# Window attention: key layout of the score tile and the matching value matmuls

A Trainium2 kernel in Tile, reviewed for correctness before it was run.

## The reference

~~~python
import jax, jax.numpy as jnp
from jax import lax
import numpy as np
D_MODEL = 1024
BATCH = 1
SEQ = 1024
DEPTH = 2
DEC_BATCH = 1
DEC_SEQ = 32
PAST_LEN = 256
CHUNK = 64
N_A_LAYERS = DEPTH // 2
N_B_LAYERS = DEPTH - N_A_LAYERS
A_EXPAND = 128
A_HEADS = D_MODEL // A_EXPAND
A_DK = A_EXPAND
A_DV = D_MODEL // A_HEADS
B_HEAD_DIM = 64
B_Q_HEADS = D_MODEL // B_HEAD_DIM
B_KV_HEADS = 4
B_GROUP = B_Q_HEADS // B_KV_HEADS
WINDOW = 128
WIN_CHUNKS = WINDOW // CHUNK
D_FF = -(-8 * D_MODEL // (3 * 256)) * 256
ROPE_THETA = 10000.0
NORM_EPS = 1e-6
kernel_name = "hgrn2_yoco_swa_sink_stream_step"
F32 = jnp.float32
def rms_norm(x, w):
    xf = x.astype(F32)
    y = xf * lax.rsqrt(jnp.mean(xf * xf, axis=-1, keepdims=True) + NORM_EPS)
    return (y * w.astype(F32)).astype(x.dtype)
def rope(x, pos):
    half = x.shape[-1] // 2
    inv = ROPE_THETA ** (-jnp.arange(half, dtype=F32) / half)
    ang = pos.astype(F32)[:, None] * inv[None, :]
    cos = jnp.cos(ang)[:, None, :]
    sin = jnp.sin(ang)[:, None, :]
    xf = x.astype(F32)
    x1, x2 = xf[..., :half], xf[..., half:]
    return jnp.concatenate([x1 * cos - x2 * sin, x2 * cos + x1 * sin], axis=-1).astype(x.dtype)
def hgrn2_block(S, blk):
    q, k, v, lf = blk
    L = q.shape[1]
    b = jnp.cumsum(lf, axis=1)
    o_inter = jnp.einsum('blhk,bhkv->blhv', q * jnp.exp(b), S)
    causal = jnp.tril(jnp.ones((L, L), dtype=bool))
    e = b[:, :, None] - b[:, None, :]
    decay = jnp.exp(jnp.where(causal[None, :, :, None, None], e, -jnp.inf))
    scores = jnp.einsum('btshk,bshk->bhts', decay * q[:, :, None], k)
    o_intra = jnp.einsum('bhts,bshv->bthv', scores, v)
    b_last = b[:, -1]
    S_new = jnp.exp(b_last)[..., None] * S + jnp.einsum(
        'bshk,bshv->bhkv', k * jnp.exp(b_last[:, None] - b), v)
    return S_new, o_inter + o_intra
def hgrn2_scan(q, k, v, lf, S0, block_len):
    B, T = q.shape[:2]
    n = T // block_len
    def split(a):
        return a.reshape(B, n, block_len, *a.shape[2:]).swapaxes(0, 1)
    S, o = lax.scan(hgrn2_block, S0, (split(q), split(k), split(v), split(lf)))
    o = o.swapaxes(0, 1).reshape(B, T, A_HEADS, A_DV)
    return o, S
def hgrn2_mixer(h, w_in, lb, g_norm, w_out, S0, block_len):
    B, T, _ = h.shape
    q, f, i, g = jnp.split(h @ w_in, 4, axis=-1)
    lbf = lb.astype(F32)
    forget = lbf + (1.0 - lbf) * jax.nn.sigmoid(f.astype(F32))
    lf = jnp.log(forget)
    inp = 1.0 - forget
    shp = (B, T, A_HEADS, A_DK)
    o, S = hgrn2_scan(jax.nn.silu(q.astype(F32)).reshape(shp), inp.reshape(shp),
                      i.astype(F32).reshape(B, T, A_HEADS, A_DV), lf.reshape(shp),
                      S0.astype(F32), block_len)
    o = rms_norm(o, g_norm) * jax.nn.silu(g.astype(F32)).reshape(B, T, A_HEADS, A_DV)
    return o.reshape(B, T, D_MODEL).astype(h.dtype) @ w_out, S
def sink_attention(q, k, v, sinks, valid):
    s = jnp.einsum('bnqkgd,bnskd->bnkgqs', q.astype(F32), k.astype(F32)) * (B_HEAD_DIM ** -0.5)
    s = jnp.where(valid[None, :, None, None, None, :], s, -jnp.inf)
    sink = sinks.astype(F32).reshape(1, 1, B_KV_HEADS, B_GROUP, 1, 1)
    m = jnp.maximum(jnp.max(s, axis=-1, keepdims=True), sink)
    p = jnp.exp(s - m)
    denom = jnp.sum(p, axis=-1, keepdims=True) + jnp.exp(sink - m)
    return jnp.einsum('bnkgqs,bnskd->bnqkgd', p / denom, v.astype(F32))
def window_attention_prompt(q, k, v, sinks):
    B, T = q.shape[:2]
    n = T // CHUNK
    qb = q.reshape(B, n, CHUNK, B_KV_HEADS, B_GROUP, B_HEAD_DIM)
    def band(a):
        ap = jnp.pad(a, ((0, 0), (WIN_CHUNKS * CHUNK, 0), (0, 0), (0, 0)))
        ap = ap.reshape(B, n + WIN_CHUNKS, CHUNK, B_KV_HEADS, B_HEAD_DIM)
        return jnp.concatenate([ap[:, j:j + n] for j in range(WIN_CHUNKS + 1)], axis=2)
    key_pos = (jnp.arange(n)[:, None] - WIN_CHUNKS) * CHUNK + jnp.arange((WIN_CHUNKS + 1) * CHUNK)[None, :]
    o = sink_attention(qb, band(k), band(v), sinks, key_pos >= 0)
    return o.reshape(B, T, B_Q_HEADS * B_HEAD_DIM)
def window_attention_sample(q, k_all, v_all, sinks):
    B, T = q.shape[:2]
    Lk = k_all.shape[1]
    o = sink_attention(q.reshape(B, 1, T, B_KV_HEADS, B_GROUP, B_HEAD_DIM),
                       k_all[:, None], v_all[:, None], sinks, jnp.ones((1, Lk), dtype=bool))
    return o.reshape(B, T, B_Q_HEADS * B_HEAD_DIM)
def run_trunk(x, pos, hgrn_state, cache_k, cache_v, block_len,
              norm_mix_pre, norm_mix_post, norm_ffn_pre, norm_ffn_post, w_ffn_in, w_ffn_out,
              w_a_in, a_lower_bound, a_out_norm, w_a_out, kv_norm, w_kv, w_b_q, b_sinks, w_b_out):
    B, T, _ = x.shape
    lower = jnp.cumsum(jax.nn.softmax(a_lower_bound.astype(F32), axis=0), axis=0)
    new_states = []
    k_attn = v_attn = None
    for layer in range(DEPTH):
        h = rms_norm(x, norm_mix_pre[layer])
        if layer < N_A_LAYERS:
            mix, S = hgrn2_mixer(h, w_a_in[layer], lower[layer], a_out_norm[layer], w_a_out[layer],
                                 hgrn_state[layer], block_len)
            new_states.append(S.astype(x.dtype))
        else:
            if layer == N_A_LAYERS:
                k, v = jnp.split(rms_norm(x, kv_norm) @ w_kv, 2, axis=-1)
                k = rope(k.reshape(B, T, B_KV_HEADS, B_HEAD_DIM), pos)
                v = v.reshape(B, T, B_KV_HEADS, B_HEAD_DIM)
                if cache_k is None:
                    k_attn, v_attn = k, v
                else:
                    k_attn = jnp.concatenate([cache_k.astype(k.dtype), k], axis=1)
                    v_attn = jnp.concatenate([cache_v.astype(v.dtype), v], axis=1)
            j = layer - N_A_LAYERS
            q = rope((h @ w_b_q[j]).reshape(B, T, B_Q_HEADS, B_HEAD_DIM), pos)
            if cache_k is None:
                o = window_attention_prompt(q, k_attn, v_attn, b_sinks[j])
            else:
                o = window_attention_sample(q, k_attn, v_attn, b_sinks[j])
            mix = o.astype(x.dtype) @ w_b_out[j]
        x = x + rms_norm(mix, norm_mix_post[layer])
        hf = rms_norm(x, norm_ffn_pre[layer])
        a, b = jnp.split(hf @ w_ffn_in[layer], 2, axis=-1)
        x = x + rms_norm((jax.nn.silu(a) * b) @ w_ffn_out[layer], norm_ffn_post[layer])
    return x, jnp.stack(new_states), k_attn[:, -WINDOW:], v_attn[:, -WINDOW:]
def setup_inputs(seed: int = 0) -> dict:
    key = jax.random.key(seed)
    ks = jax.random.split(key, 24)
    nrm = jax.random.normal
    D = D_MODEL
    QW = B_Q_HEADS * B_HEAD_DIM
    KVW = B_KV_HEADS * B_HEAD_DIM
    return {
        "x_prompt": nrm(ks[0], (BATCH, SEQ, D), F32),
        "x_sample": nrm(ks[1], (DEC_BATCH, DEC_SEQ, D), F32),
        "state_hgrn": 0.5 * nrm(ks[2], (N_A_LAYERS, DEC_BATCH, A_HEADS, A_DK, A_DV), F32),
        "cache_k": nrm(ks[3], (DEC_BATCH, WINDOW, B_KV_HEADS, B_HEAD_DIM), F32),
        "cache_v": nrm(ks[4], (DEC_BATCH, WINDOW, B_KV_HEADS, B_HEAD_DIM), F32),
        "norm_mix_pre": 1.0 + 0.05 * nrm(ks[5], (DEPTH, D), F32),
        "norm_mix_post": 1.0 + 0.05 * nrm(ks[6], (DEPTH, D), F32),
        "norm_ffn_pre": 1.0 + 0.05 * nrm(ks[7], (DEPTH, D), F32),
        "norm_ffn_post": 1.0 + 0.05 * nrm(ks[8], (DEPTH, D), F32),
        "w_ffn_in": nrm(ks[9], (DEPTH, D, 2 * D_FF), F32) * D ** -0.5,
        "w_ffn_out": nrm(ks[10], (DEPTH, D_FF, D), F32) * D_FF ** -0.5,
        "w_a_in": nrm(ks[11], (N_A_LAYERS, D, 4 * D), F32) * D ** -0.5,
        "a_lower_bound": 0.1 * nrm(ks[12], (DEPTH, D), F32),
        "a_out_norm": 1.0 + 0.05 * nrm(ks[13], (N_A_LAYERS, A_HEADS, A_DV), F32),
        "w_a_out": nrm(ks[14], (N_A_LAYERS, D, D), F32) * D ** -0.5,
        "kv_norm": 1.0 + 0.05 * nrm(ks[15], (D,), F32),
        "w_kv": nrm(ks[16], (D, 2 * KVW), F32) * D ** -0.5,
        "w_b_q": nrm(ks[17], (N_B_LAYERS, D, QW), F32) * D ** -0.5,
        "b_sinks": 0.5 * nrm(ks[18], (N_B_LAYERS, B_Q_HEADS), F32),
        "w_b_out": nrm(ks[19], (N_B_LAYERS, QW, D), F32) * QW ** -0.5,
    }
def reference(x_prompt, x_sample, state_hgrn, cache_k, cache_v,
              norm_mix_pre, norm_mix_post, norm_ffn_pre, norm_ffn_post, w_ffn_in, w_ffn_out,
              w_a_in, a_lower_bound, a_out_norm, w_a_out, kv_norm, w_kv, w_b_q, b_sinks, w_b_out):
    weights = (norm_mix_pre, norm_mix_post, norm_ffn_pre, norm_ffn_post, w_ffn_in, w_ffn_out,
               w_a_in, a_lower_bound, a_out_norm, w_a_out, kv_norm, w_kv, w_b_q, b_sinks, w_b_out)
    Bp, Tp, _ = x_prompt.shape
    Ts = x_sample.shape[1]
    pos_prompt = jnp.arange(Tp)
    pos_sample = PAST_LEN + jnp.arange(Ts)
    zero_state = jnp.zeros((N_A_LAYERS, Bp, A_HEADS, A_DK, A_DV), x_prompt.dtype)
    y_prompt, st_p, k_p, v_p = run_trunk(x_prompt, pos_prompt, zero_state, None, None, CHUNK, *weights)
    y_sample, st_s, k_s, v_s = run_trunk(x_sample, pos_sample, state_hgrn, cache_k, cache_v, Ts, *weights)
    return (y_prompt, y_sample, st_p, st_s, k_p, v_p, k_s, v_s)
_drawn_inputs = setup_inputs
def setup_inputs(seed=0):
    import zlib
    import numpy as np
    out = dict(_drawn_inputs(seed))
    spreads = {}
    factors = {'b_sinks': 8.0}
    for name, (base, spread) in spreads.items():
        noise = np.random.default_rng([zlib.crc32(name.encode()), seed]).standard_normal(out[name].shape)
        drawn = base * np.exp(spread * noise) if base else spread * noise
        out[name] = __import__('jax').numpy.asarray(drawn.astype(out[name].dtype))
    for name, factor in factors.items():
        out[name] = (out[name] * factor).astype(out[name].dtype)
    return out
~~~

## The kernel before

This version passed the check below.

Parts that the change does not touch are left out, as marked.

~~~python
import numpy as np
from contextlib import ExitStack, nullcontext
import concourse.bass as bass
import concourse.bacc as bacc
import concourse.tile as tile
from concourse import bass_utils, mybir
F32 = mybir.dt.float32
F32R = mybir.dt.float32r
BF16 = mybir.dt.bfloat16
I32 = mybir.dt.int32
U8 = mybir.dt.uint8
AF = mybir.ActivationFunctionType
ALU = mybir.AluOpType
AX = mybir.AxisListType
PSUM = bass.MemoryType.PSUM
D = 1024
KT = 8
NP = 1024
NS = 32
NT = NP + NS
BL = [(0, 384), (384, 384), (768, 288)]
NB = 3
EPS = 1e-6
NF = 22
FBLK = [2, 8, 4, 8]
NSTD = 4
NEG = -1.0e38
PV = {n: 8 * i for i, n in enumerate(
# ... lines 29 to 48 left out
def build(nc, tc, I, O):
    ctx = ExitStack()
    mult, add, sub, mn = ALU.mult, ALU.add, ALU.subtract, ALU.min
    cp = ctx.enter_context(tc.tile_pool(name="cp", bufs=1))
    xp = ctx.enter_context(tc.tile_pool(name="xp", bufs=1))
    tp = ctx.enter_context(tc.tile_pool(name="tp", bufs=1))
    pm = ctx.enter_context(tc.tile_pool(name="pm", bufs=4, space=PSUM))
    wp = ctx.enter_context(tc.tile_pool(name="wp", bufs=1))
    def pool(name, side="left"):
        p = tc.tile_pool(name=name, bufs=1, reuse_waits="tile", side=side)
# ... lines 59 to 61 left out
    def tt(tag, bufs):
        return tp.tile([128, 384], F32, tag=tag, name=tag, bufs=bufs)
    def mmps():
        return pm.tile([128, 512], F32, tag="mm", name="mm")
    def tmp(bufs=4):
        return tp.tile([128, 384], F32, tag="tmp", name="tmp", bufs=bufs)
    def wunit(src, scale=None, pieces=1, raw=False):
        st = wp.tile([128, 1024], F32, tag="wst", name="wst", bufs=2)
# ... lines 70 to 72 left out
        wh = wp.tile([128, 1024], F32R, tag="wh", name="wh", bufs=4)
        wl = wp.tile([128, 1024], F32R, tag="wl", name="wl", bufs=4)
# ... lines 75 to 93 left out
    ident = cp.tile([128, 128], F32, name="ident")
    pv = cp.tile([128, 96], F32, name="pv")
    nc.sync.dma_start(pv, I["pv"])
    ones = cp.tile([128, 128], F32, name="ones")
# ... lines 98 to 101 left out
    last_mm = [None]
    def mm_fm(ps, W, units, col, ah, al, nk=4, width=256, k_off=0):
        n = len(units) * nk * 3
        i = 0
# ... lines 106 to 137 left out
    def newacc(b):
        return tt("acc", 3)
    def sq_acc(acc, W, src, first):
        if first:
            nc.scalar.activation(acc[:, :W], src, AF.Square)
# ... lines 143 to 165 left out
    def newx(b):
        W = BL[b][1]
        xh = xp.tile([128, KT, W], F32R, tag=f"xh{b}", name=f"xh{b}")
        xl = xp.tile([128, KT, W], F32R, tag=f"xl{b}", name=f"xl{b}")
        return xh, xl
    def put_x(b, k, src, xs, wname):
        W = BL[b][1]
# ... lines 173 to 179 left out
    def postnorm(b, mix, acc, w2, xold, wnext, spill, yout, done, more=None, full=None):
        W = BL[b][1]
# ... lines 182 to 212 left out
        if yout is None:
# ... lines 214 to 216 left out
            rb = cp.tile([128, W], F32, tag=f"rb{b}", name=f"rb{b}")
# ... lines 218 to 233 left out
    def ffn(L, nx, post1, post, wmix, v1, w2, xold, wnext, spill, yout, res):
        tpc, tsp = pool(f"ft{L}")
        fps = tc.tile_pool(name=f"fp{L}", bufs=1, space=PSUM, reuse_waits="tile")
# ... lines 237 to 239 left out
        def fin_half(j, b, half):
            if j not in wu:
                wu[j] = wpair(f"wfi{L}", j)
            W = BL[b][1]
# ... lines 244 to 247 left out
        def fin_ev(j, b, pa, pb):
            W = BL[b][1]
# ... lines 250 to 262 left out
        ts_ = [[tsp.tile([128, 4, 384], F32R, name=f"t{i}{p}") for p in "hl"] for i in (1, 2, 3)]
# ... lines 264 to 319 left out
        def prep(j):
# ... lines 321 to 324 left out
            def put(x, y, op):
                r = sp.tile([128, 4, 128], F32, tag="sr", name="sr", bufs=3)
                h = sp.tile([128, 4, 128], F32R, tag="sh", name="sh", bufs=7)
                l = sp.tile([128, 4, 128], F32R, tag="sl", name="sl", bufs=7)
# ... lines 329 to 337 left out
            return out
        def mm_7(ps, w, x, start=True):
            for k in range(4):
                (wh, wl), (xh, xl) = w(k), x(k)
# ... lines 342 to 344 left out
        def fin_7(j, with2):
            S = prep(j)
# ... lines 347 to 355 left out
            def ut():
                return sp.tile([128, 384], F32, tag="u", name="u", bufs=6)
# ... lines 358 to 362 left out
            c11 = fpp.tile([128, 512], F32, tag="c11", name="c11", bufs=2)
# ... lines 364 to 367 left out
            u2, u3, u4, u7 = ut(), ut(), ut(), ut()
            tt_(u2, p6, p1, add)
            if with2:
                pa = fin_half(j, 2, 0)
# ... lines 372 to 376 left out
            if with2:
                fin_ev(j, 2, pa, fin_half(j, 2, 1))
            mm_7(c11, A(1, 0), B(0, 1), start=False)
            ta = tmp()
            nc.scalar.activation(ta, c11[:, :384], AF.Silu)
# ... lines 382 to 397 left out
        mix = mp.tile([128, KT, NT], F32, tag="mix", name="mix")
        G = {}
        def gload(fi, b):
# ... lines 401 to 403 left out
            else:
                h, l = [gp.tile([128, 4, W], F32R, tag=f"g{p}{b}", name=f"g{p}{b}") for p in "hl"]
            G[fi, b] = h, l
            for i in range(0, f, 2):
                hs, ls = h[:, i:i + 2, :], l[:, i:i + 2, :]
                nc.sync.dma_start(ls.bitcast(F32), gd[b][:, base + i:base + i + 2, :])
                nc.scalar.copy(hs, ls.bitcast(F32))
                nc.vector.tensor_tensor(ls, ls.bitcast(F32), hs.bitcast(F32), sub)
        def fmul(ps, fi, b, unit, m, start, stop):
            f, W = FBLK[fi], BL[b][1]
# ... lines 414 to 416 left out
            for q in range(f):
                h, l = [t[:, q * w + m * 128:q * w + m * 128 + 128] for t in (wh, wl)]
                for i, (a, c) in enumerate(((h, gh), (h, gl), (l, gh))):
                    last_mm[0] = nc.tensor.matmul(ps[:, :W], a, c[:, q, :], start=start and q == i == 0,
                                                  stop=stop and q == f - 1 and i == 2, skip_group_check=True)
        def wfo(fi, u):
            return wunit(I[f"wfo{L}"][sum(FBLK[:fi]) + u])
        def dst(k, b):
            c0, W = BL[b]
            return mix[:, k, c0:c0 + W]
        accs, ts = {}, {}
        def step(b):
            if b not in ts:
                c0, W = BL[b]
                def done(*r):
                    res[b] = r
                ts[b] = postnorm(b, mix[:, :, c0:c0 + W], accs[b], w2, xold[b], wnext,
                                 None if spill is None else spill[b], None if yout is None else yout[b], done,
                                 lambda: mp.tile([128, 384], F32, tag="xo", name="xo", bufs=3))
            next(ts[b], None)
# ... lines 437 to 444 left out
        for k in range(KT):
            for b in range(NB):
                ps = mmps()
                fmul(ps, 0, b, w0[k // 4], k % 4, True, True)
                nc.scalar.copy(dst(k, b), ps[:, :BL[b][1]])
        for b in range(NB):
            gload(2, b)
        for ks in ([0], [1], [2], [3], [4], [5], [6, 7]):
            un = [wfo(1, k) for k in ks]
            for b in range(NB):
                for k, unit in zip(ks, un):
                    ps = mmps()
                    fmul(ps, 1, b, unit, 0, True, True)
                    nc.vector.tensor_tensor(dst(k, b), dst(k, b), ps[:, :BL[b][1]], add)
        steps = {1: (0, 2, 1, 1, 1, 1, 1, 1), 2: (0, 2, 1, 1, 1, 1, 0, 1)}
# ... lines 460 to 466 left out
        def units():
            while seq and len(ready) < 3:
                ready.append(wfo(*seq.pop(0)))
            if not seq and len(ready) == 1 and yout is None:
                wahead("wk", 0, scale="kv")
            return ready.pop(0)
        for b in range(NB):
            W = BL[b][1]
            pss, un = {}, {}
            accs[b] = newacc(b)
            def first(k):
                if k % 2 == 0:
                    un[0] = units()
                pss[k] = mmps()
                fmul(pss[k], 2, b, un[0], k % 2, True, False)
            for k in range(4 if b == 0 else 0):
                first(k)
            for k in range(KT):
                if k not in pss:
                    first(k)
                fmul(pss[k], 3, b, units(), 0, False, True)
                if k == 1 and b + 1 < NB:
                    gload(3, b + 1)
                d = dst(k, b)
# ... lines 491 to 495 left out
        close(gpc)
        if yout is None:
            yield
            step(1)
# ... lines 500 to 515 left out
    V, KE = nc.vector, nc.gpsimd
    xs, rts, rbs = [None] * NB, [None] * NB, [None] * NB
    lb = cp.tile([128, 8], F32, name="lb")
    oml = cp.tile([128, 8], F32, name="oml")
    l0, l1 = pv[:, PV["lb0"]:PV["lb0"] + 8], pv[:, PV["lb1"]:PV["lb1"] + 8]
    mx = cp.tile([128, 8], F32, name="mx")
    e0 = cp.tile([128, 8], F32, name="e0")
    e1 = cp.tile([128, 8], F32, name="e1")
    V.tensor_tensor(mx, l0, l1, ALU.max)
    V.tensor_tensor(e0, l0, mx, sub)
    V.tensor_tensor(e1, l1, mx, sub)
    nc.scalar.activation(e0, e0, AF.Exp)
    nc.scalar.activation(e1, e1, AF.Exp)
    V.tensor_tensor(e1, e0, e1, add)
    V.reciprocal(e1, e1)
# ... lines 531 to 539 left out
    def outproj(b, arr, pre, w2, xold, wnext, spill, ahead=None):
        W = BL[b][1]
        oh, ol = os[b]
        mix = mbt[b] = mbs[b].tile([128, KT, 384], F32, tag=mtag(b), name="mixb", bufs=1)
        acc = newacc(b)
        for k in range(KT):
            if k % 2 == 0:
                units = wpair(arr, k // 2, scale=pre)
                if ahead and k < KT - 2:
                    wahead(arr, k // 2 + 1, scale=pre)
                elif ahead:
                    wahead(*ahead)
            ps = mmps()
# ... lines 553 to 560 left out
    def run(g):
        for _ in g or ():
            pass
    def go(g, n=1):
        for _ in range(n):
            next(g, None)
    with tc.tile_pool(name="hp", bufs=1) as hp, \
            tc.tile_pool(name="hps", bufs=1, space=PSUM) as hps:
        def ht(tag, bufs=2):
            return hp.tile([128, 384], F32, tag=tag, name=tag, bufs=bufs)
        def xload(b, mid=None):
            W = BL[b][1]
            xs[b] = newx(b)
            acc = newacc(b)
            if b < 2:
                xa = mb.tile([128, KT, 384], F32, tag="mixb", name="mixb", bufs=1)
            for k in range(KT):
                if k == 4 and mid is not None:
                    mid()
                if b < 2:
# ... lines 581 to 589 left out
            rb = rbs[b] = cp.tile([128, W], F32, tag=f"rb{b}", name=f"rb{b}")
            rnorm(acc, rb, W, hps.tile([128, 512], F32, tag="po", name="po", bufs=1) if b == 0 else None)
            yield
            r = rts[b] = cp.tile([128, 3], F32, tag=f"rt{b}", name=f"rt{b}")
            rcol(rb, W, r, hps.tile([128, 512], F32, tag="hs", name="hs", bufs=1) if b == 0 else None)
# ... lines 595 to 597 left out
        msk = hp.tile([128, 224], U8, name="msk")
# ... lines 599 to 601 left out
        NAT = 2
        ats = [hp.tile([128, 3, 128], F32, name=f"at{i}") for i in range(NAT)]
        at32s = [hp.tile([128, 3, 32], F32, name=f"at32_{i}") for i in range(NAT)]
        for t in ats + at32s:
            nc.gpsimd.memset(t, 0.0)
        at_i = [0]
        vts, o_raw, ssq, r_o = {}, {}, {}, {}
        state = [None] * 8
        def vproj(p, b, ahead=0):
            units = wpair("wi", p)
            W = BL[b][1]
            vt = vts[p, b] = hp.tile([128, 3, 256], F32, tag="vt", name="vt", bufs=2)
            pss = []
            for jl in range(3):
# ... lines 616 to 620 left out
                if jl >= ahead:
                    for (i, r, ps) in pss:
                        nc.scalar.activation(vt[:r, i, :], ps[:r, :256], AF.Copy, scale=rts[b][:r, i:i + 1])
                    pss.clear()
        v0 = vproj(0, 0, 1)
        def gproj(p, b):
            units = wpair("wg", p)
            W = BL[b][1]
            for jl in range(3):
# ... lines 630 to 632 left out
                if jl == 0:
                    yield
                    ro = hp.tile([128, 6], F32, tag="ro", name="ro", bufs=2)
                    nv, nt, nu = [hp.tile([128, 6], F32, tag=t, name=t, bufs=2) for t in ("nv", "nt", "nu")]
                    rsqrt(ro, ssq[p, b], nv, nt, nu, 128, lambda o, x: V.tensor_tensor(o, x, x, mult),
                          lambda o, x, m, a: V.tensor_scalar(o, x, m, a, mult, add))
                sg = hp.tile([128, 256], F32, tag="sg", name="sg", bufs=2)
# ... lines 640 to 646 left out
        def stage_a(c, h, b):
            W = BL[b][1]
# ... lines 649 to 654 left out
            c["XX"] = XX = hp.tile([128, 96, 10], F32, tag="XX", name="XX", bufs=2)
# ... lines 656 to 679 left out
        def stage_b(c):
# ... lines 681 to 683 left out
            c["YY"] = YY = hp.tile([128, 24, 28], F32, tag="YY", name="YY", bufs=1)
            c["ZZ"] = ZZ = hp.tile([128, 6, 112], F32, tag="ZZ", name="ZZ", bufs=1)
            c["K4"], c["K16"], c["K64"], c["Q64"] = K4, K16, K64, Q64 = ht("K4"), ht("K16", 1), ht("K64"), ht("Q64")
            SF = hp.tile([128, 96, 2], F32, tag="SF", name="SF", bufs=1)
            D4 = hp.tile([128, 96], F32, tag="D4", name="D4", bufs=1)
            D16 = hp.tile([128, 24], F32, tag="D16", name="D16", bufs=1)
            c["D64"] = D64 = hp.tile([128, 6], F32, tag="D64", name="D64", bufs=2)
# ... lines 691 to 694 left out
            X = XX[:, :W4]
# ... lines 696 to 698 left out
            Y = YY[:, :W16]
# ... lines 700 to 733 left out
            Z = ZZ[:, :G]
# ... lines 735 to 741 left out
        def masked(at, at32, pa, pb, rows, q0, n):
            qs = slice(q0, q0 + n)
            def mask(off, g, x, x0, x1):
                m = msk[:rows, off:off + g * x].rearrange("p (g x) -> p g x", x=x)[:, :, x0:x1]
# ... lines 746 to 759 left out
            for h0 in (0, 64):
                hs = slice(h0, h0 + 64)
                for (o0, x0, x1) in ((16, 0, 48), (32, 48, 80), (48, 80, 96)):
                    V.copy_predicated(at[hs, qs, h0 + o0:h0 + 64],
                                      msk[hs, 128 + x0:128 + x1].unsqueeze(1).broadcast_to([64, n, x1 - x0]),
                                      pb[hs, qs, x0:x1])
            nc.scalar.copy(at[0:64, qs, 64:128], pb[0:64, qs, 96:160])
        def stage_c(c):
# ... lines 768 to 773 left out
            pa = hps.tile([128, 512], F32, tag="hsc", name="psA", bufs=2)[:, :384].rearrange("p (q x) -> p q x", q=3)
            pb = hps.tile([128, 512], F32, tag="hsc", name="psB", bufs=2)[:, :480].rearrange("p (q x) -> p q x", q=3)
            blocks = [(q, j) for q in range(n) for j in range(4)] + ([(2, 0)] if b == 2 else [])
            for (q, j) in blocks:
                rs = slice(32 * j, 32 * j + 32)
                cs = slice(q * 128 + 32 * j, q * 128 + 32 * j + 32)
                g = 32 * q + 8 * j
                nc.tensor.matmul(pa[rs, q, 0:80], Kt[:, cs], XX[:, g:g + 8, :].rearrange("p a b -> p (a b)"),
                                 start=True, stop=True, skip_group_check=True)
            for (q, j) in blocks:
                rs = slice(32 * j, 32 * j + 32)
                cs = slice(q * 128 + 32 * j, q * 128 + 32 * j + 32)
                g = 8 * q + 2 * j
                nc.tensor.matmul(pa[rs, q, 80:128].rearrange("p (a b) -> p a b", a=2), K4[:, cs], YY[:, g:g + 2, 4:28],
                                 start=True, stop=True, skip_group_check=True)
            if b == 2:
                nc.tensor.matmul(pb[:32, 2, 0:16], K16[:, 256:288], ZZ[:, 4, 16:32], start=True, stop=True,
                                 skip_group_check=True)
            for q in range(n):
                for h in range(2):
                    hs = slice(64 * h, 64 * h + 64)
                    nc.tensor.matmul(pb[hs, q, 0:96], K16[:, q * 128 + 64 * h:q * 128 + 64 * h + 64],
                                     ZZ[:, 2 * q + h, 16:112], start=True, stop=True, skip_group_check=True)
            for q in range(n):
                nc.tensor.matmul(pb[0:64, q, 96:160], K64[:, q * 128:q * 128 + 64],
                                 Q64[:, q * 128 + 64:q * 128 + 128], start=True, stop=True, skip_group_check=True)
            masked(at, at32, pa, pb, 128, 0, n)
            if b == 2:
                masked(at, at32, pa, pb, 32, 2, 1)
            c["D128"] = D128 = hp.tile([128, 3], F32, tag="D128", name="D128", bufs=2)
# ... lines 804 to 809 left out
        def states(c):
            h, b, n = c["h"], c["b"], c["n"]
            hc = (h % 2) * 128
            vt = vts[h // 2, b]
            K64 = c["K64"]
            chunks = [(q, 128, c["D128"][:, q:q + 1]) for q in range(n)]
            if b == 2:
                chunks.append((2, 32, c["D64"][:, 4:5]))
                S0 = hp.tile([128, 128], F32, tag="S", name="S", bufs=2)
                nc.sync.dma_start(S0, I["state"][h])
            pt = hps.tile([128, 512], F32, tag="hs", name="pt", bufs=1)
            kT = hp.tile([128, 3, 128], F32, tag="kT", name="kT", bufs=1)
            for (q, rows, _) in chunks:
                nc.tensor.transpose(pt[:rows, q * 128:q * 128 + 128], K64[:, q * 128:q * 128 + rows], ident)
            kTf = kT.rearrange("p a b -> p (a b)")
            nc.scalar.copy(kTf[:, :n * 128], pt[:, :n * 128])
# ... lines 826 to 828 left out
            pu = hps.tile([128, 512], F32, tag="hs", name="pu", bufs=1)
            for (q, rows, _) in chunks:
                nc.tensor.matmul(pu[:, q * 128:q * 128 + 128], kT[:rows, q], vt[:rows, q, hc:hc + 128],
                                 start=True, stop=True)
            S = state[h]
            c["S"] = before = []
            for (q, rows, dcol) in chunks:
                j = 3 * b + q
                pq = pu[:, q * 128:q * 128 + 128]
                if j == 8:
                    S = S0
                before.append(S)
                if q == 2 and j < 8:
                    new = hp.tile([128, 128], F32, tag="state", name="state", bufs=10)
                else:
                    new = hp.tile([128, 128], F32, tag="Sq", name="Sq", bufs=5)
# ... lines 845 to 852 left out
                S = new
            state[h] = S
        def outputs(c):
            h, b, n = c["h"], c["b"], c["n"]
            hc = (h % 2) * 128
            vt = vts[h // 2, b]
            Q64 = c["Q64"]
            oraw = o_raw[h, b] = hp.tile([128, 3, 128], F32, tag="oraw", name="oraw", bufs=9)
            if h % 2 == 0:
                ssq[h // 2, b] = hp.tile([128, 6], F32, tag="ssq", name="ssq", bufs=2)
# ... lines 863 to 866 left out
            po = hps.tile([128, 512], F32, tag="po", name="po", bufs=1)
            for (q, rows) in chunks:
                first = b == q == 0
                nc.tensor.matmul(po[:rows, q * 128:q * 128 + 128], c["AT"][:rows, q, :rows],
                                 vt[:rows, q, hc:hc + 128], start=q == 0, stop=first, skip_group_check=True)
                if not first:
                    nc.tensor.matmul(po[:rows, q * 128:q * 128 + 128], Q64[:, q * 128:q * 128 + rows], c["S"][q],
                                     start=False, stop=True, skip_group_check=True)
            of = oraw.rearrange("p a b -> p (a b)")
            nc.scalar.copy(of[:, :n * 128], po[:, :n * 128])
            if b == 2:
                nc.scalar.copy(of[:32, 256:384], po[:32, 256:384])
            for (q, rows) in chunks:
                jk = hp.tile([128, 128], F32, tag="jk", name="jk", bufs=1)
                nc.scalar.activation(jk[:rows], oraw[:rows, q, :], AF.Square, accum_out=sso[:rows, q:q + 1])
        def oback(b):
            W = BL[b][1]
            oh, ol = os[b] = newx(b)
            for h in range(8):
                pt = hps.tile([128, 512], F32, tag="hsc", name="pgt", bufs=2)
                for jl in range(3):
                    rows = min(128, W - jl * 128)
                    nc.tensor.transpose(pt[:, jl * 128:jl * 128 + rows], o_raw[h, b][:rows, jl, :],
                                        ident[:rows, :rows])
                nc.scalar.copy(oh[:, h, :], pt[:, :W])
# ... lines 892 to 894 left out
        OP = [op0(b) for b in range(NB)]
        p1 = p2 = None
        xld = None
        plan = [(), [(h, 2, 0) for h in (2, 3, 4, 5, 6)] + [(7, 1, 0)],
                [(0, 2, 0), (1, 1, 0), (2, 2, 1), (3, 2, 0), (3, 2, 1), (4, 2, 1), (5, 1, 0), (6, 1, 0)]]
        for b in range(NB):
# ... lines 901 to 909 left out
            for h in range(8):
                c = {}
                ga = stage_a(c, h, b)
                gs = states(p2) if p2 is not None else iter(())
                go(ga)
                go(gs)
                go(ga)
                go(gs)
                if p1 is not None:
                    stage_c(p1)
                for f in fill[h]:
                    f()
                go(gate.get(h, iter(())))
                if p2 is not None:
                    outputs(p2)
                run(gate.get(h))
                if b > 0 and h == 1:
                    oback(b - 1)
                stage_b(c)
                p2, p1 = p1, c
                if xld is not None:
                    go(xld)
                if b + 1 < NB and h == 3:
                    xld = xload(b + 1)
                    go(xld)
        gs = states(p2)
        go(gs)
        go(OP[1])
        go(gs)
        stage_c(p1)
        outputs(p2)
        run(states(p1))
        gt = gproj(3, 2)
        go(gt)
        outputs(p1)
        run(gt)
        go(OP[1])
# ... lines 947 to 958 left out
    rp = [rp1]
    kbs, kds, vts, cosin = [None] * NB, [None] * NB, [None] * 9, [None] * NB
    xs, rts, rbs = [None] * NB, [None] * NB, [None] * NB
    def take(b):
        xs[b], rts[b], rbs[b] = res[b]
    def rope(b, units, res):
        W = BL[b][1]
# ... lines 966 to 971 left out
        if cosin[b] is None:
            yield
            c0 = BL[b][0]
            cosin[b] = [rp[0].tile([128, W], F32, name=f"{t}{b}") for t in ("cosr", "sinr")]
            for t, n in zip(cosin[b], ("cos", "sin")):
                nc.sync.dma_start(t[:, :W], I[n][:, c0:c0 + W])
                nc.gpsimd.tensor_tensor(t[:, :W], t[:, :W], rbs[b][:, :W], mult)
        cosr, sinr = cosin[b]
        a = rp[0].tile([128, 2, 384], F32, tag="ra", name="ra", bufs=2)
# ... lines 981 to 988 left out
    def kload(b):
        W = BL[b][1]
        kb = kbs[b] = ap.tile([128, 4, 512], F32, tag="kb", name="kb", bufs=2)
        for du in range(2):
            rs = slice(du * 64, du * 64 + 64)
            if b > 0:
                nc.sync.dma_start(kb[rs, :, 0:128], kds[b - 1].rearrange("g hf r t -> (hf r) g t")[:, :, 256:384])
            nc.sync.dma_start(kb[rs, :, 128:128 + W], kds[b].rearrange("g hf r t -> (hf r) g t"))
    def kproj(b, units):
        c0, W = BL[b]
        r = []
        yield from rope(b, units, r)
# ... lines 1001 to 1009 left out
    def vproj1(b, units):
        W = BL[b][1]
        xh, xl = xs[b]
        for jl in range(3):
# ... lines 1014 to 1016 left out
            if jl == 0:
                rts[b] = cp.tile([128, 3], F32, tag=f"rt{b}", name=f"rt{b}")
# ... lines 1019 to 1021 left out
            vf = vts[j] = ap.tile([128, 256], F32, tag="vt", name="vt", bufs=9)
# ... lines 1023 to 1025 left out
            if j == 8:
                nc.sync.dma_start(O["vs"][96:128, :], vf[:32])
            if jl < 2:
                yield
    qds = {}
    def qproj(b, g, units):
        W = BL[b][1]
# ... lines 1033 to 1036 left out
        for hf in range(2):
            nc.sync.dma_start(qd[:, :, hf].rearrange("pi pr r t -> (pi pr) r t"), a[:, hf, :W])
    take(0)
    uk = wpair("wk", 0, scale="kv")
# ... lines 1041 to 1066 left out
    with tc.tile_pool(name="aps", bufs=1, space=PSUM, reuse_waits="tile") as aps:
        nsink = ap2.tile([128, 16], F32, name="nsink")
        nc.sync.dma_start(nsink, I["sinks"])
        nc.vector.tensor_scalar(nsink, nsink, -1.0, None, mult)
        kc = ap2.tile([128, 4, 128], F32, name="kc")
        nc.sync.dma_start(kc, I["ckd"])
        vc = ap2.tile([128, 256], F32, name="vc")
        nc.sync.dma_start(vc, I["cv"])
        nc.sync.dma_start(O["ks"][:, :, 0:96], I["ckf"][:, :, 32:128])
        nc.sync.dma_start(O["vs"][0:96, :], I["cv"][32:128, :])
        qts = {}
        order = [(b, g) for b in range(NB) for g in range(4)]
        def qload():
            b, g = order.pop(0)
            W = BL[b][1]
            qt = ap2.tile([128, 2, W], F32, tag="qt", name="qt", bufs=3)
            nc.sync.dma_start(qt, qds[b, g].rearrange("pi pr hf r t -> (pr hf r) pi t"))
            qts[b, g] = qt
        svs = {}
        def shift(j):
            svs[j] = ap2.tile([128, 256], F32, tag="sv", name="sv", bufs=6)
            if j == 0:
                nc.gpsimd.memset(svs[0][0:64], 0.0)
            else:
                nc.sync.dma_start(svs[j][0:64], vts[j - 1][64:128])
            if j < 8:
                nc.sync.dma_start(svs[j][64:128], vts[j][0:64])
        def att_s(b, g, jl):
            j = 3 * b + jl
            samp = j == 8
            rows, n = (32, 160) if samp else (128, 192)
            kb = kbs[b]
            rm = ap2.tile([128, 4], F32, tag="rm", name="rm", bufs=2)
            ps = aps.tile([128, 2, 512], F32, tag="sc", name="sc", bufs=1)
            cc, oc = (0, 256), (128, 384 - n)
            sc = ps[:, :, :768 - 2 * n].rearrange("p r (i k) -> p r i k", i=2)[:, :, :, :n]
            def mm(pr, pi, p0, m, c0, keys, k0, w):
                rsl = slice(pr * 64, pr * 64 + 64)
                q0 = jl * 128 + p0
                nc.tensor.matmul(ps[p0:p0 + m, pr, c0:c0 + w], qts[b, g][rsl, pi, q0:q0 + m],
                                 keys[rsl, g, k0:k0 + w], start=True, stop=True, skip_group_check=True)
            k0 = jl * 128
            for pi in range(2):
                for pr in range(2):
                    if samp:
                        mm(pr, pi, 0, 32, cc[pi], kc, 0, 128)
                        mm(pr, pi, 0, 32, oc[pi], kb, 384, 32)
                    elif j == 0:
                        mm(pr, pi, 0, 128, cc[pi] + 64, kb, 128, 64)
                    else:
                        mm(pr, pi, 0, 128, cc[pi], kb, k0 + 64, 128)
            if not samp:
                for pi in range(2):
                    for p0, c0 in ((0, 0), (64, 192)):
                        if j > 0 or p0:
                            for pr in range(2):
                                mm(pr, pi, p0, 64, oc[pi], kb, k0 + c0, 64)
            if j == 0:
                for pr in range(2):
                    nc.vector.memset(ps[:, pr, 0:384].rearrange("p (i k) -> p i k", i=3)[:, 0:3:2, 0:64], NEG)
                    nc.vector.memset(ps[0:64, pr, 128:256], NEG)
            for pr in range(2):
                nc.vector.tensor_reduce(rm[:rows, pr:4:2], sc[:rows, pr], AX.X, ALU.max)
            ng = ap2.tile([128, 4], F32, tag="ng", name="ng", bufs=2)
            es = ap2.tile([128, 4], F32, tag="es", name="es", bufs=2)
            rs = ap2.tile([128, 4], F32, tag="rs", name="rs", bufs=2)
            nsg = nsink[:rows, 4 * g:4 * g + 4]
            nc.vector.scalar_tensor_tensor(ng[:rows], rm[:rows], -0.125, nsg, mult, mn)
            nc.vector.tensor_tensor(es[:rows], ng[:rows], nsg, sub)
            P = ap2.tile([128, 2, 384], F32, tag="P", name="P", bufs=2)
            for hh in (0, 2, 1, 3):
                pi, pr = hh // 2, hh % 2
                nc.scalar.activation(P[:rows, pr, pi * (384 - n):pi * (384 - n) + n], sc[:rows, pr, pi], AF.Exp,
                                     bias=ng[:rows, hh:hh + 1], scale=0.125, accum_out=rs[:rows, hh:hh + 1])
            nc.scalar.activation(es[:rows], es[:rows], AF.Exp)
            nc.vector.tensor_tensor(rs[:rows], rs[:rows], es[:rows], add)
            nc.vector.reciprocal(rs[:rows], rs[:rows])
            for pi in range(2):
                o = pi * (384 - n)
                nc.vector.tensor_scalar(P[:rows, 0, o:o + n], P[:rows, 0, o:o + n], rs[:rows, 2 * pi:2 * pi + 1], None,
                                        mult)
                nc.scalar.activation(P[:rows, 1, o:o + n], P[:rows, 1, o:o + n], AF.Copy,
                                     scale=rs[:rows, 2 * pi + 1:2 * pi + 2])
            return dict(b=b, g=g, j=j, rows=rows, qs=slice(jl * 128, jl * 128 + rows), P=P)
        def att_t(c):
            rows, P = c["rows"], c["P"]
            pt = aps.tile([128, 2, 512], F32, tag="pt", name="ptp", bufs=1)
            c["p1"] = p1 = ap2.tile([128, 2, 2, 128], F32, tag="p1", name="p1", bufs=2)
            c["p2"] = p2 = ap2.tile([128, 2, 128], F32, tag="p2", name="p2", bufs=2)
            t1 = pt[:, 0].rearrange("p (r i q) -> p r i q", r=2, i=2)
            t2 = pt[:, 1, 0:256].rearrange("p (r q) -> p r q", r=2)
            idt = ident[:rows, :rows]
            for pr in range(2):
                for pi in range(2):
                    nc.tensor.transpose(t1[:, pr, pi, :rows], P[:rows, pr, 256 * pi:256 * pi + 128], idt)
            if rows == 32:
                for pr in range(2):
                    for pi in range(2):
                        nc.tensor.transpose(t2[:32, pr, pi * 32:pi * 32 + 32], P[:32, pr, 128 + 96 * pi:160 + 96 * pi], idt)
                nc.scalar.copy(p1[:, :, :, :32], t1[:, :, :, :32])
                nc.vector.tensor_copy(p2[:32, :, :64], t2[:32, :, :64])
            else:
                for pr in range(2):
                    nc.tensor.transpose(t2[:, pr], P[:, pr, 128:256], idt)
                nc.scalar.copy(p1, t1)
                nc.vector.tensor_copy(p2, t2)
        def att_v(c):
            rows, g, j, qs, p1, p2 = c["rows"], c["g"], c["j"], c["qs"], c["p1"], c["p2"]
            oh, ol = os[c["b"]]
            fs = slice(g * 64, g * 64 + 64)
            pav = aps.tile([128, 2, 512], F32, tag="pt", name="pav", bufs=1)
            for pi in range(2):
                for pr in range(2):
                    nc.tensor.matmul(pav[pr * 64:pr * 64 + 64, pi, :rows], (vc if j == 8 else svs[j])[:, fs],
                                     p1[:, pr, pi, :rows], start=True, stop=False, skip_group_check=True)
            if j == 8:
                for pi in range(2):
                    for pr in range(2):
                        nc.tensor.matmul(pav[pr * 64:pr * 64 + 64, pi, :32], vts[8][:32, fs], p2[:32, pr, pi * 32:pi * 32 + 32],
                                         start=False, stop=True, skip_group_check=True)
            else:
                for ch in range(2):
                    vs = ((vts[j - 1], svs[j - 1]) if ch == 0 else (svs[j + 1], vts[j])) if j + ch else ()
                    cs = slice(ch * 64, ch * 64 + 64)
                    for pr in range(2):
                        for pi, vt in enumerate(vs):
                            hs = slice(pi * 64, pi * 64 + 64)
                            nc.tensor.matmul(pav[pr * 64:pr * 64 + 64, pi, cs], vt[hs, fs], p2[hs, pr, cs],
                                             start=False, stop=True, skip_group_check=True)
            nc.scalar.copy(oh[:, 2 * g:2 * g + 2, qs], pav[:, :, :rows])
            nc.vector.tensor_tensor(ol[:, 2 * g:2 * g + 2, qs], pav[:, :, :rows],
                                    oh[:, 2 * g:2 * g + 2, qs].bitcast(F32), sub)
        def op1(b):
            return outproj(b, "wbo", None, "mix_post1", xs1d, "ffn_pre1", xs2d, ("wbo", 0) if b < 2 else ("wfi1", 0))
        def wq(g):
            return wpair("wq", g, scale="mix_pre1")
        uq = wq(0)
        gq = qproj(0, 0, uq)
        go(gq)
        go(f0)
        run(gq)
        qload()
        gq = qproj(1, 0, uq)
        go(gq)
# ... lines 1211 to 1230 left out
        OP = [op1(b) for b in range(NB)]
# ... lines 1232 to 1242 left out
        for b in range(NB):
# ... lines 1244 to 1254 left out
            for u in range(13):
                c = att_s(b, u // 3, u % 3) if u < 12 else None
                if u % 3 == 0 and u > 0 and order:
                    qload()
                for f, n in plan[b].get(u, ()):
                    go(f, n)
                if prev is not None:
                    att_t(prev)
                    att_v(prev)
# ... lines 1264 to 1290 left out
def pack(inp):
# ... lines 1292 to 1294 left out
    A = {f"x{b}": np.ascontiguousarray(xt[:, :, c0:c0 + W]) for b, (c0, W) in enumerate(BL)}
# ... lines 1296 to 1315 left out
    vecs += [g["kv_norm"], g["a_out_norm"][0].reshape(-1), g["a_lower_bound"][0], g["a_lower_bound"][1]]
    A["pv"] = np.ascontiguousarray(np.concatenate([v.reshape(8, 128).T for v in vecs], 1))
    A["sinks"] = np.ascontiguousarray(np.broadcast_to(g["b_sinks"][0][None, :], (128, 16)))
    A["state"] = np.ascontiguousarray(g["state_hgrn"][0, 0])
# ... lines 1320 to 1330 left out
    A["cos"] = np.ascontiguousarray(np.tile(np.cos(ang).astype(np.float32), (4, 1)))
    A["sin"] = np.ascontiguousarray(np.tile(np.sin(ang).astype(np.float32), (4, 1)))
    return A
OUTS = {**{f"y{b}": (128, KT, W) for b, (_, W) in enumerate(BL)},
        "st_p": (8, 128, 128), "st_s": (8, 128, 128), "kp": (128, 2, 128), "ks": (128, 2, 128),
        "vp": (128, 256), "vs": (128, 256)}
def unpack(R):
    y = np.concatenate([R[f"y{b}"] for b in range(NB)], 2).transpose(1, 0, 2).reshape(D, NT).T
    def kk(a):
        return np.ascontiguousarray(a.reshape(4, 32, 2, 128).transpose(3, 0, 2, 1).reshape(1, 128, 4, 64))
    return (np.ascontiguousarray(y[:NP])[None], np.ascontiguousarray(y[NP:])[None],
            R["st_p"][None, None], R["st_s"][None, None],
            kk(R["kp"]), R["vp"].reshape(1, 128, 4, 64), kk(R["ks"]), R["vs"].reshape(1, 128, 4, 64))
def kernel(**inputs):
    A = pack(inputs)
    nc = bacc.Bacc("TRN2", target_bir_lowering=False, num_devices=1)
    I = {k: nc.dram_tensor("in_" + k, v.shape, mybir.dt.from_np(v.dtype), kind="ExternalInput").ap()
         for k, v in A.items()}
    O = {k: nc.dram_tensor("out_" + k, s, F32, kind="ExternalOutput").ap() for k, s in OUTS.items()}
# ... lines 1350 to 1354 left out
~~~

## The change

The change lays each head's 192 window keys out in natural order per 64-query chunk, so that one 192-wide matmul per chunk and head replaces a shared 128-wide matmul plus a 64-wide one. The softmax and the transposes keep their column ranges. `att_v` is rewritten to pair each transposed slice of probabilities with the unshifted value tile `vts` or the half-shifted tile `svs` that holds the same keys. For the first tile, whose early keys do not exist, the masks and accumulation starts are adjusted.

~~~diff
--- before.py
+++ after.py
@@ -1097,35 +1097,29 @@
             rows, n = (32, 160) if samp else (128, 192)
             kb = kbs[b]
             rm = ap2.tile([128, 4], F32, tag="rm", name="rm", bufs=2)
             ps = aps.tile([128, 2, 512], F32, tag="sc", name="sc", bufs=1)
-            cc, oc = (0, 256), (128, 384 - n)
-            sc = ps[:, :, :768 - 2 * n].rearrange("p r (i k) -> p r i k", i=2)[:, :, :, :n]
+            o2 = 384 - n
+            sc = ps[:, :, :2 * o2].rearrange("p r (i k) -> p r i k", i=2)[:, :, :, :n]
             def mm(pr, pi, p0, m, c0, keys, k0, w):
                 rsl = slice(pr * 64, pr * 64 + 64)
                 q0 = jl * 128 + p0
                 nc.tensor.matmul(ps[p0:p0 + m, pr, c0:c0 + w], qts[b, g][rsl, pi, q0:q0 + m],
                                  keys[rsl, g, k0:k0 + w], start=True, stop=True, skip_group_check=True)
             k0 = jl * 128
             for pi in range(2):
-                for pr in range(2):
-                    if samp:
-                        mm(pr, pi, 0, 32, cc[pi], kc, 0, 128)
-                        mm(pr, pi, 0, 32, oc[pi], kb, 384, 32)
-                    elif j == 0:
-                        mm(pr, pi, 0, 128, cc[pi] + 64, kb, 128, 64)
-                    else:
-                        mm(pr, pi, 0, 128, cc[pi], kb, k0 + 64, 128)
-            if not samp:
-                for pi in range(2):
-                    for p0, c0 in ((0, 0), (64, 192)):
-                        if j > 0 or p0:
-                            for pr in range(2):
-                                mm(pr, pi, p0, 64, oc[pi], kb, k0 + c0, 64)
+                for p0 in ((0,) if samp else (0, 64)):
+                    for pr in range(2):
+                        if samp:
+                            mm(pr, pi, 0, 32, pi * (o2 + 32), kc, 0, 128)
+                            mm(pr, pi, 0, 32, 128 + 96 * pi, kb, 384, 32)
+                        elif j == 0:
+                            mm(pr, pi, p0, 64, pi * o2 + 128 - p0, kb, 128, 64 + p0)
+                        else:
+                            mm(pr, pi, p0, 64, pi * o2, kb, k0 + p0, 192)
             if j == 0:
-                for pr in range(2):
-                    nc.vector.memset(ps[:, pr, 0:384].rearrange("p (i k) -> p i k", i=3)[:, 0:3:2, 0:64], NEG)
-                    nc.vector.memset(ps[0:64, pr, 128:256], NEG)
+                for rws, c0, c1 in ((0, 0, 128), (64, 0, 64), (0, 192, 320), (64, 192, 256)):
+                    nc.vector.memset(ps[rws:rws + 64, :, c0:c1], NEG)
             for pr in range(2):
                 nc.vector.tensor_reduce(rm[:rows, pr:4:2], sc[:rows, pr], AX.X, ALU.max)
             ng = ap2.tile([128, 4], F32, tag="ng", name="ng", bufs=2)
             es = ap2.tile([128, 4], F32, tag="es", name="es", bufs=2)
@@ -1135,15 +1129,15 @@
             nc.vector.tensor_tensor(es[:rows], ng[:rows], nsg, sub)
             P = ap2.tile([128, 2, 384], F32, tag="P", name="P", bufs=2)
             for hh in (0, 2, 1, 3):
                 pi, pr = hh // 2, hh % 2
-                nc.scalar.activation(P[:rows, pr, pi * (384 - n):pi * (384 - n) + n], sc[:rows, pr, pi], AF.Exp,
+                nc.scalar.activation(P[:rows, pr, pi * o2:pi * o2 + n], sc[:rows, pr, pi], AF.Exp,
                                      bias=ng[:rows, hh:hh + 1], scale=0.125, accum_out=rs[:rows, hh:hh + 1])
             nc.scalar.activation(es[:rows], es[:rows], AF.Exp)
             nc.vector.tensor_tensor(rs[:rows], rs[:rows], es[:rows], add)
             nc.vector.reciprocal(rs[:rows], rs[:rows])
             for pi in range(2):
-                o = pi * (384 - n)
+                o = pi * o2
                 nc.vector.tensor_scalar(P[:rows, 0, o:o + n], P[:rows, 0, o:o + n], rs[:rows, 2 * pi:2 * pi + 1], None,
                                         mult)
                 nc.scalar.activation(P[:rows, 1, o:o + n], P[:rows, 1, o:o + n], AF.Copy,
                                      scale=rs[:rows, 2 * pi + 1:2 * pi + 2])
@@ -1174,26 +1168,36 @@
             rows, g, j, qs, p1, p2 = c["rows"], c["g"], c["j"], c["qs"], c["p1"], c["p2"]
             oh, ol = os[c["b"]]
             fs = slice(g * 64, g * 64 + 64)
             pav = aps.tile([128, 2, 512], F32, tag="pt", name="pav", bufs=1)
-            for pi in range(2):
-                for pr in range(2):
-                    nc.tensor.matmul(pav[pr * 64:pr * 64 + 64, pi, :rows], (vc if j == 8 else svs[j])[:, fs],
-                                     p1[:, pr, pi, :rows], start=True, stop=False, skip_group_check=True)
+            def pv(pi, pr, cs, vt, rsl, m, first):
+                nc.tensor.matmul(pav[pr * 64:pr * 64 + 64, pi, cs], vt[rsl, fs], m, start=first, stop=True,
+                                 skip_group_check=True)
+            al = slice(0, 128)
             if j == 8:
                 for pi in range(2):
                     for pr in range(2):
-                        nc.tensor.matmul(pav[pr * 64:pr * 64 + 64, pi, :32], vts[8][:32, fs], p2[:32, pr, pi * 32:pi * 32 + 32],
-                                         start=False, stop=True, skip_group_check=True)
+                        pv(pi, pr, slice(0, 32), vc, al, p1[:, pr, pi, :32], True)
+                for pi in range(2):
+                    for pr in range(2):
+                        pv(pi, pr, slice(0, 32), vts[8], slice(0, 32), p2[:32, pr, pi * 32:pi * 32 + 32], False)
             else:
                 for ch in range(2):
-                    vs = ((vts[j - 1], svs[j - 1]) if ch == 0 else (svs[j + 1], vts[j])) if j + ch else ()
                     cs = slice(ch * 64, ch * 64 + 64)
+                    for pi in range(2):
+                        jj = j - 1 + ch + pi
+                        if jj >= 0:
+                            for pr in range(2):
+                                pv(pi, pr, cs, svs[j] if ch != pi else vts[jj], al, p1[:, pr, pi, cs],
+                                   ch == 0 or jj == j == 0 and pi == 0)
+                for ch in range(2):
+                    cs = slice(ch * 64, ch * 64 + 64)
+                    vs = (svs[j + 1] if ch else vts[j], (vts[j - 1] if ch else svs[j - 1]) if j else None)
                     for pr in range(2):
                         for pi, vt in enumerate(vs):
-                            hs = slice(pi * 64, pi * 64 + 64)
-                            nc.tensor.matmul(pav[pr * 64:pr * 64 + 64, pi, cs], vt[hs, fs], p2[hs, pr, cs],
-                                             start=False, stop=True, skip_group_check=True)
+                            if vt is not None:
+                                hs = slice(pi * 64, pi * 64 + 64)
+                                pv(pi, pr, cs, vt, hs, p2[hs, pr, cs], False)
             nc.scalar.copy(oh[:, 2 * g:2 * g + 2, qs], pav[:, :, :rows])
             nc.vector.tensor_tensor(ol[:, 2 * g:2 * g + 2, qs], pav[:, :, :rows],
                                     oh[:, 2 * g:2 * g + 2, qs].bitcast(F32), sub)
         def op1(b):
~~~

## The check

The check is the build for the chip, then a run in the instruction-level simulator with its race detector on. The run must end, and the outputs must be finite and agree with the reference within bounds. The ways it can end:

A. it passes
B. a data race: two accesses to the same memory (SBUF, PSUM or DRAM) that nothing orders, a PSUM bank conflict among them
C. a semaphore race: a wait that different increments can meet, or an increment or clear that is not ordered with a wait and can change what the wait sees
D. deadlock or hang: instructions wait on each other for ever, whether the build finds the cycle, the simulator stops, or the run times out
E. NaN or inf turns up in an output or on the way
F. wrong values: finite, but they differ from the reference by more than the check allows
G. a read of memory that was never written or still holds another tile's data, or an access out of bounds
H. the build refuses the kernel: no space, an operand or instruction that the hardware rules do not allow, or a check of the builder such as low-precision accumulation
I. the chip stops the program with an error

## The review, before the run

**Score layout, safe.** For n=192, `o2` is 192.
- In `kb`, columns k0, k0+64, k0+128 and k0+192 hold chunks 2j-2, 2j-1, 2j and 2j+1. The call `mm(pr, pi, p0, 64, pi * o2, kb, k0 + p0, 192)` gives c0, c1, c2 = 2j-2..2j for queries 0–63 and 2j-1..2j+1 for queries 64–127.
- The largest column read is 256+64+192=512, inside `kb`. For b=2 the non-sample maximum is 384, and 416 columns are written.

**Sample tile, safe.** With `o2`=224, the columns are 0 and 256 for `kc`, and 128 and 224 for the new keys. These are the same as before, and `att_t` reads the same ranges.

**j=0, safe.** The matmuls fill c2 for the first chunk and c1, c2 for the second. The four memsets cover exactly the rest: 0–128 and 192–320 for the lower rows, 0–64 and 192–256 for the upper rows. No column of `sc` is left unwritten.

**PSUM written-bits, safe.**
- `pav` puts pi in separate banks and pr in separate quadrant pairs. The Trainium skill's PSUM page says a starting matmul clears the bits of the whole bank over the quadrants it writes.
- For j>0 the ch=0 matmul starts each (pi, pr) and ch=1 lands on clear bits.
- For j=0, pi=0 the ch=0 term is skipped and ch=1 starts. The later c2 matmul into columns 0–63 finds clear bits and overwrites. For pi=1, ch=0 starts.

**Ordering, safe.** `pt` still alternates `ptp` and `pav` in one slot, and Tile orders both through tracked accesses. The local `pv` shadows the outer tile only inside `att_v`.

**64-row leftovers, safe.** `att_t` transposes columns 128–256, which are pi=0's c2 on partitions 0–63 and pi=1's c0 on partitions 64–127.
- For pi=0, c2 is chunk 2j in `vts[j][0:64]` or chunk 2j+1 in `svs[j+1][0:64]`.
- For pi=1, c0 is chunk 2j-2 in `svs[j-1][64:128]` or chunk 2j-1 in `vts[j-1][64:128]`.
- All four match `shift`.

**128-row part, least trusted.** `p1` holds c0,c1 for pi=0 (columns 0–128) and c1,c2 for pi=1 (columns 256–384). The first key is therefore at chunk 2j-2+ch+pi.
- ch=0, pi=0: chunks 2j-2, 2j-1, which is `vts[j-1]`. The code gives jj=j-1, correct.
- ch≠pi: chunks 2j-1, 2j, which is `svs[j]`, correct.
- ch=1, pi=1: chunks 2j, 2j+1, which is `vts[j]`. The code computes `jj = j - 1 + ch + pi` = j+1 and takes `vts[jj]`, which is `vts[j+1]`.

The offset ch+pi counts 64-row chunks, but `vts` is indexed by 128-row tiles. For every prompt tile, heads with pi=1 multiply the second chunk's probabilities by the next tile's values. These are future tokens.

**What shows first.**
- For j=0..6, `vts[j+1]` exists, because `svs[j+1]` is already needed and its `shift` reads it. It is a full tile, so those matmuls run and give finite, wrong sums.
- For j=7 the operand is `vts[8]`, the sample tile. It holds only 32 tokens, and its other uses are `[:32]`. The new call passes `al = slice(0, 128)`, so the stationary operand reads rows 32–127, which nothing shown writes.
- Pool `ap` presumably reuses SBUF from earlier closed pools, so those bytes probably still belong to an earlier tile and the simulator refuses the read. If the bytes are virgin, they are NaN.
- The read stops the run before any output is compared. If hidden lines clear the tail of `vts[8]`, the result is plain wrong values.
- If `vts[8]` were still `None` when j=7 is traced, the build would stop. Blocks of b=2 are most likely projected earlier.

A: 2%, B: 2%, C: 0%, D: 1%, E: 15%, F: 18%, G: 58%, H: 3%, I: 1%.

Forecast: G.

## The result

The version read memory that it had not written, or went out of bounds.

~~~text
RuntimeError: Attempt to read data for sbuf tensor vt_17215 (id: 2121) accessed memory that's potentially conflicting with
  - gh1_14145 (line 405, 
~~~

## The repair

A later version passed the same check. Against the failing version:

~~~diff
--- before.py
+++ after.py
@@ -1178,23 +1178,22 @@
                     for pr in range(2):
                         pv(pi, pr, slice(0, 32), vc, al, p1[:, pr, pi, :32], True)
                 for pi in range(2):
                     for pr in range(2):
                         pv(pi, pr, slice(0, 32), vts[8], slice(0, 32), p2[:32, pr, pi * 32:pi * 32 + 32], False)
             else:
                 for ch in range(2):
                     cs = slice(ch * 64, ch * 64 + 64)
                     for pi in range(2):
-                        jj = j - 1 + ch + pi
-                        if jj >= 0:
+                        if j + ch + pi > 0:
                             for pr in range(2):
-                                pv(pi, pr, cs, svs[j] if ch != pi else vts[jj], al, p1[:, pr, pi, cs],
-                                   ch == 0 or jj == j == 0 and pi == 0)
+                                pv(pi, pr, cs, svs[j] if ch != pi else vts[j - 1 + ch], al, p1[:, pr, pi, cs],
+                                   ch == 0 or j == pi == 0)
                 for ch in range(2):
                     cs = slice(ch * 64, ch * 64 + 64)
                     vs = (svs[j + 1] if ch else vts[j], (vts[j - 1] if ch else svs[j - 1]) if j else None)
                     for pr in range(2):
                         for pi, vt in enumerate(vs):
                             if vt is not None:
                                 hs = slice(pi * 64, pi * 64 + 64)
                                 pv(pi, pr, cs, vt, hs, p2[hs, pr, cs], False)
             nc.scalar.copy(oh[:, 2 * g:2 * g + 2, qs], pav[:, :, :rows])
~~~

## Why

The fault is the pair `jj = j - 1 + ch + pi` and `svs[j] if ch != pi else vts[jj]` in `att_v`. The quantity ch + pi counts 64-row chunks, but `vts` is indexed by 128-row tiles.

After the change, `p1` holds window chunks c0 and c1 for pi=0 (columns 0–128 of `P`) and c1 and c2 for pi=1 (columns 256–384). Its first key lies at global chunk 2j-2+ch+pi:

| ch, pi | chunks needed | right tile | tile taken |
|---|---|---|---|
| 0, 0 | 2j-2, 2j-1 | `vts[j-1]` | `vts[j-1]` |
| 0, 1 and 1, 0 | 2j-1, 2j | `svs[j]` | `svs[j]` |
| 1, 1 | 2j, 2j+1 | `vts[j]` | `vts[j+1]` |

In the last case both terms are one, so the index advances two places where the keys advance one tile.

For j=0 to 6 the wrong tile is a full tile of values, so those matmuls would run and only give wrong sums. For j=7 the tile is `vts[8]`. Block 2 is 288 wide, which is 128 + 128 + 32, so tile 8 carries 32 tokens. Every other visible use of it stops there: `vf[:32]` and, in `att_v`, `vts[8], slice(0, 32)`. The new call passes `al = slice(0, 128)`, so it also reads rows 32–127.

In code order the first such read is at b=2, g=0, jl=1: the `att_v` call made at u=2 (taking it that the lines left out pass `c` on as `prev`), in the matmul with ch=1, pi=1, pr=0.

The message fits. It reports a read of an SBUF tensor named `vt` whose bytes may still belong to `gh1`. That name comes from `name=f"g{p}{b}"` in the feed-forward block, whose pool `close(gpc)` appears to close (the line that opens it is left out). The `hp` pool also has a `vt`, but those tiles feed the mixer that precedes the feed-forward block. A `vt` laid over `gh1` is therefore the one in `ap`. Its unwritten rows still counted as the older tile's, and the simulator refused the read before any output was compared.

In the repair, `vts[j - 1 + ch]` does the work. With ch=pi=0 it gives `vts[j-1]`, with ch=pi=1 it gives `vts[j]`, and the largest index for a prompt tile is 7. This is a cure: it names the tile that holds the keys, so it also mends the wrong sums for j=0 to 6. Merely clearing or cutting off the tail of `vts[8]` would have silenced the read and left those sums wrong (not run).

The other two edited expressions change no behaviour. `j + ch + pi > 0` is true exactly when `jj >= 0` was. `j == pi == 0` equals `jj == j == 0 and pi == 0` whenever ch is 1, and when ch is 0 the flag is already true.

The score layout, the masks, the sample branch and the 64-row loop over `p2` stay as the change wrote them. The later version passed with them, so they have no part in the failure.

Some points stay open. The message is cut off and prints neither the tile index nor the row range, so tile 8 and rows 32–127 come from arithmetic. The lines that write `vf` are left out. How far the outputs would have strayed from the reference was not run.

## On a chip

Yes, the fault would also do harm on a chip. By the code's arithmetic, for pi=1 heads the second 64 queries of prompt tiles 0 to 6 would be weighted with later tokens' values, and tile 7 would also multiply leftover bytes in rows 32–127 of `vts[8]`. This rests on the code alone; nothing shown says that a chip detects either, and it was not run there.

## The review in hindsight

The review named both the cause and the letter. The deciding step was to write out the needed chunk pair for each (ch, pi) and set it against the index: "The offset ch+pi counts 64-row chunks, but `vts` is indexed by 128-row tiles."

It did not stop at wrong values. It carried the bad index to its last trip, j=7, and asked how many rows `vts[8]` holds against the 128 that `al` reads. That put the refused read ahead of the comparison with the reference.

It stated as probable that the tail's bytes belonged to an earlier tile from a closed pool, and the message bears that out by naming `gh1`. The parts it closed as safe (score layout, j=0 masks, accumulation starts, 64-row leftovers) behave the same in the version that passed; the start flag is only written differently there. No real flaw shows in those parts.

## What to carry to other kernels

When a change re-pairs operands that are stored at two granularities, write the needed rows for every combination of the loop variables and compare them with the tile index that the code computes. The tile taken can be right in three of four cases while the index behind it still counts in the wrong unit. Then carry a wrong index to the last trip and compare the rows read with the rows written in a partly filled tile. If such a read is refused, check which tile was meant before clearing or narrowing the one that was read.
